# A change to a kernel

A Trainium2 kernel in raw Bass. Each change is traced through the code before it is run; then its result is given, and at the end why.

## The inputs

From the reference program:

~~~python
D_MODEL = 1024
BATCH = 1
SEQ = 128
DEPTH = 2
DEC_BATCH = 1
DEC_SEQ = 256
PAST_LEN = 128
GRID_W = 64
N_EVEN = (DEPTH + 1) // 2
N_ODD = DEPTH // 2
LRU_WIDTH = D_MODEL // 2
LRU_HEADS = 8
LRU_BLOCK = LRU_WIDTH // LRU_HEADS
LRU_C = 8.0
LRU_CONV = 4
SC_WIDTH = D_MODEL // 2
SC_CONV = 3
IN_WIDTH = 2 * LRU_WIDTH + 3 * SC_WIDTH
N_HEADS = 16
HEAD_DIM = D_MODEL // N_HEADS
WIN_R = 8
WIN_C = 16
Q_BLOCK = 128
D_FF = 2816
N_EXPERTS = 8
TOP_K = 2
EPS = 1e-6
NEG_INF = -1e30
kernel_name = "hybrid_diffusion_rglru_shortconv_natten_moe_step"
~~~

The reference program's inputs, by name, type and shape:

~~~text
x_prompt: float32 [1, 128, 1024]
x_sample: float32 [1, 256, 1024]
state_lru: float32 [1, 1, 2, 512]
cache_k: float32 [1, 1, 16, 128, 64]
cache_v: float32 [1, 1, 16, 128, 64]
c: float32 [1, 1024]
c_ctx: float32 [1024]
norm1_g: float32 [2, 1024]
norm2_g: float32 [2, 1024]
w_mod: float32 [2, 1024, 6144]
b_mod: float32 [2, 6144]
w_in: float32 [1, 1024, 2560]
lru_conv_w: float32 [1, 4, 512]
lru_conv_b: float32 [1, 512]
lru_wa: float32 [1, 2, 8, 64, 64]
lru_ba: float32 [1, 2, 512]
lru_wx: float32 [1, 2, 8, 64, 64]
lru_bx: float32 [1, 2, 512]
lru_lam: float32 [1, 2, 512]
sc_conv_w: float32 [1, 3, 512]
sc_conv_b: float32 [1, 512]
w_out: float32 [1, 1024, 1024]
ffn_w_gate: float32 [1, 1024, 2816]
ffn_w_up: float32 [1, 1024, 2816]
ffn_w_down: float32 [1, 2816, 1024]
w_qkv: float32 [1, 1024, 3072]
w_o: float32 [1, 1024, 1024]
rpb: float32 [1, 16, 15, 31]
w_router: float32 [1, 1024, 8]
moe_w_gate: float32 [1, 8, 1024, 2816]
moe_w_up: float32 [1, 8, 1024, 2816]
moe_w_down: float32 [1, 8, 2816, 1024]
final_g: float32 [1024]
~~~

## The kernel

This version passes the check below. Parts that the changes do not touch are left out, as marked.

~~~python
from contextlib import ExitStack
import numpy as np
import concourse.bass as bass
from concourse import mybir
F32 = mybir.dt.float32
F32R = mybir.dt.float32r
I32 = mybir.dt.int32
U32 = mybir.dt.uint32
ALU = mybir.AluOpType
ACT = mybir.ActivationFunctionType
AX_X = mybir.AxisListType.X
P = 128
D = 1024
KC = D // P
T_PROMPT, T_SAMPLE = 128, 256
TILES = (T_PROMPT + T_SAMPLE) // P
# ... lines 17 to 20 left out
LC = LRU_W // P
LRU_C = 8.0
D_FF = 2816
SF = 256
WIDTH = [SF] * (D_FF // SF - 1) + [SF // 2] * 2
# ... lines 26 to 28 left out
EXPERTS = 8
# ... lines 30 to 39 left out
COL = {}
def columns():
    at = 0
    for name, n in (("c", 8), ("c_ctx", 8), ("norm1", 16),
                    ("norm2", 16), ("conv_w", 16), ("conv_b", 4), ("ba", 8), ("bx", 8), ("lam", 8),
                    ("sc_w", 12), ("sc_b", 4), ("state", 8)):
        COL[name] = at
        at += n
    return at
N_COLS = columns()
assert N_COLS <= P
MODS = 6 * D
GROUP = 1024
# ... lines 53 to 59 stand in the diff
WORK = 18560
POOLED = SLOTS * SLOT + UNIT + WORK + 2 * KC * W
E_BLOCKS = [512] * (D_FF // 512) + [D_FF % 512]
BLOCK, E_UNIT = 6, 2048
GU_AT, DN_AT = [0, 4, 10, 16, 22, 28], [8, 14, 20, 26, 32, 34]
E_UNITS = {}
# ... lines 66 to 74 left out
ROUNDS_MAX = EXPERTS * TILES
LIST_ROW, LIST_N, LIST_LAST = ROUNDS_MAX, 2 * ROUNDS_MAX, 2 * ROUNDS_MAX + 1
def shape_constants():
    k = np.zeros((P, N_CONST), np.float32)
    p = np.arange(P)
    k[:, C_ID:C_ID + P] = np.eye(P)
    k[:, C_BEFORE:C_BEFORE + P] = p[:, None] < p[None, :]
    k[:, C_ONES:C_ONES + P] = 1.0
    q, w = ((P - 1 - p) % GRID_W)[:, None], np.arange(GRID_W)[None, :]
    start = np.clip(q - WIN_C // 2, 0, GRID_W - WIN_C)
# ... lines 85 to 93 stand in the diff
        at_ = slice(8 * (t - 1), 8 * t)
        k[:, C_EXP2:][:, at_] = np.arange(8)
        k[:, C_ROW2:][:, at_] = np.arange(8) * (P * TILES) + P * t
# ... lines 97 to 99 left out
def hybrid_step(nc, consts, x_prompt, x_sample, state_lru, cache_k, cache_v, c, c_ctx, norm1_g, norm2_g,
# ... lines 101 to 104 left out
    ctx = ExitStack()
    with ctx:
        def sb(name, shape, dt=F32):
# ... lines 108 to 116 stand in the diff
            work = first.enter_context(nc.sbuf_tensor("work", [P, WORK], F32))
            xn = first.enter_context(nc.sbuf_tensor("xn", [P, KC * W], F32))
            hn_t = first.enter_context(nc.sbuf_tensor("hn_t", [P, KC, W], F32))
        with ExitStack() as first:
            ring_split = first.enter_context(nc.sbuf_tensor("ring_split", [P, SLOTS, SLOT], F32R))
            extra_split = first.enter_context(nc.sbuf_tensor("extra_split", [P, UNIT], F32R))
            split = first.enter_context(nc.sbuf_tensor("split", [P, 2, 2, KC, 2 * SF], F32R))
            first.enter_context(nc.sbuf_tensor("after_split", [P, WORK - SPLIT], F32))
            hi_x = first.enter_context(nc.sbuf_tensor("hi_x", [P, KC * W], F32R))
            lo_x = first.enter_context(nc.sbuf_tensor("lo_x", [P, KC * W], F32R))
        with ExitStack() as first:
            e_raw = [first.enter_context(nc.sbuf_tensor(f"e_raw{n}", [P, BLOCK, E_UNIT], F32)) for n in range(2)]
            first.enter_context(nc.sbuf_tensor("under_hi", [P, BLOCK * E_UNIT], F32))
            xg = first.enter_context(nc.sbuf_tensor("xg", [P, D], F32))
            first.enter_context(nc.sbuf_tensor("under_x", [P, 2 * D], F32))
            y_out = first.enter_context(nc.sbuf_tensor("y_out", [P, D], F32))
            first.enter_context(nc.sbuf_tensor("under_h", [P, D + 160], F32))
            fin_b = first.enter_context(nc.sbuf_tensor("fin_b", [P, D], F32))
            got = first.enter_context(nc.sbuf_tensor("got", [P, 2, D], F32))
# ... lines 136 to 142 left out
        k_sb = sb("k_sb", [P, N_CONST])
# ... lines 144 to 152 left out
        zeros = route[:, 0:256]
        router = sb("router", [P, KC, EXPERTS])
        assert sum(WIDTH) == D_FF and STEPS % SLOTS == 0 and STEPS % 2 == 0
        def at(off, *dims):
            n = int(np.prod(dims))
            v = work[:, off:off + n]
            if len(dims) == 2:
                v = v.rearrange("p (a b) -> p a b", a=dims[0])
            if len(dims) == 3:
                v = v.rearrange("p (a b c) -> p a b c", a=dims[0], b=dims[1])
            return v
        ident = k_sb[:, C_ID:C_ID + P]
        before = k_sb[:, C_BEFORE:C_BEFORE + P]
        ones = k_sb[:, C_ONES:C_ONES + P]
        xn_tok = xn[:, 0:TILES * D].rearrange("p (t d) -> p t d", t=TILES)
# ... lines 168 to 200 left out
        vc = at(o + D, D)
        p_buf = mod_extra[:, 768:1920].rearrange("p (a b) -> p a b", a=3)
        pt_buf = at(o + 2 * D, 2, 384)
        kc_tok = at(o + 2 * D, D)
        k_out = v_tok[:, 2, :]
        sums = at(o + 3 * D, TILES, HEADS)
        nmx = at(o + 3 * D + 50, 2, 1)
        o_tok = [xn[:, D:2 * D], xn[:, 2 * D:3 * D]]
        assert o + 3 * D + 52 <= WORK
        ffn_buf = at(SPLIT, SF), at(SPLIT + SF, SF)
        hn_hi = hi_x[:, :].rearrange("p (k w) -> p k w", k=KC)
        hn_lo = lo_x[:, :].rearrange("p (k w) -> p k w", k=KC)
        last_row, no_extra, last_at = small[:, 16:17], small[:, 17:18], small[:, 18:24]
        last_hot = [vec_rows[:, 0, :], vec_rows[:, 1, :], cols[:, :]]
# ... lines 215 to 244 stand in the diff
            ("const", "x", "vec", "bd", "cache", "bias", "router"))
        s_vc, s_fin = sem("ld_vc"), sem("ld_fin")
        ring_full = [sem(f"ring_full{s}") for s in range(SLOTS)]
# ... lines 248 to 285 left out
        st_kv = sem("st_kv")
        bias_ok = sem("bias_ok")
        sc_ps, max_ok, p_ok, pt_ps, pt_ok, pv = (sem(n) for n in
# ... lines 289 to 299 stand in the diff
        collected = [sem(f"collected{t}") for t in range(TILES)]
        pos_ok, weights_ok, last_ok = sem("pos_ok"), sem("weights_ok"), sem("last_row_ok")
# ... lines 302 to 311 stand in the diff
        F_O = F_QKV + 6
        F_MOE = F_O + 2
        n_dma = [1] * F_FFN + [2] * STEPS + [1] * (F_MOE - F_QKV)
# ... lines 315 to 405 left out
        for kind, eng, of in (("x", "d", range(4)), ("c", "a", range(1)), ("gate", "a", range(16)), ("c", "a", range(1, 4)),
                              ("b", "a", range(4)), ("v", "d", range(4)), ("g", "a", range(4))):
# ... lines 408 to 410 left out
        for kind, m, _ in items:
# ... lines 412 to 417 left out
        for kind, m, eng in items:
# ... lines 419 to 438 left out
        def _(sp):
# ... lines 440 to 443 left out
            def mod_block(b):
                for n in (2 * b, 2 * b + 1):
                    if n >= 4:
                        sp.wait_ge(mod_used, n - 3)
                    wl, at_ = w_mod[b // 12].rearrange(kview, p=P), b % 12 * 512
# ... lines 449 to 499 left out
            def unit_fill(e, c):
                kind, j, n = E_UNITS[c]
                if kind == "down":
                    f0, nf = 4 * j + n * E_BLOCKS[j] // 256, E_BLOCKS[j] // 256
                    dst, src = by_f(raw(c)), wde[:, bass.ds(e, 1), f0:f0 + nf].rearrange("p e f d -> p (e f) d")
                else:
                    wt = wge if kind == "gate" else wue
                    dst = by_k(raw(c))
                    src = wt[:, bass.ds(e, 1), 4 * n:4 * n + 4, 512 * j:512 * j + E_BLOCKS[j]]\
                        .rearrange("p e k f -> p (e k) f")
                sp.dma_start(dst, src).then_inc(unit_full(c)[0], 16)
# ... lines 511 to 522 left out
            sp.wait_ge(route_ok, 1)
# ... lines 524 to 529 left out
            for t in range(TILES):
                sp.wait_ge(y_fin, t + 1)
                dst = y_prompt[0] if t == 0 else y_sample[0, (t - 1) * P:t * P, :]
                sp.dma_start(dst, finished(t)).then_inc(st_y, 16)
            sp.wait_ge(st_y, 16 * TILES)
        @block.gpsimd
        def _(pool):
            n_chain = [0]
            def ordered(ins):
                n_chain[0] += 1
                ins.then_inc(chain_p, 1)
                pool.wait_ge(chain_p, n_chain[0])
            pool.memset(cond, 0.0).then_inc(cond_zero, 1)
            pool.memset(zeros, 0.0).then_inc(zero_ok, 1)
# ... lines 544 to 548 left out
            for d in range(2):
                for g, wt in enumerate((lru_wa, lru_wx)):
                    for b in range(2):
                        dst = bd[64 * b:64 * b + 64, (2 * d + g) * LC:(2 * d + g + 1) * LC, 64 * b:64 * b + 64]
                        src = wt[0, d].rearrange("(c b) i j -> b i c j", b=2)[b]
                        pool.dma_start(dst, src).then_inc(s_bd, 16)
            pool.dma_start(router[:, :, :], w_router[0].rearrange("(k p) e -> p k e", p=P)).then_inc(s_router, 16)
            bias_rows = b_mod.rearrange("l f -> (l f)")
            for r in range(4):
                at_ = (3 * r + 2) * GROUP
                pool.dma_start(mod_bias, bias_rows[at_:at_ + GROUP].partition_broadcast(2)).then_inc(mod_bias_in, 16)
# ... lines 560 to 563 left out
                pool.dma_start(mod_rows[:, at_:at_ + GROUP], mod_row).then_inc(mod_stored, 16)
            pool.wait_ge(mod_taken, LAST_TAKE)
            for r in range(1, 4):
                c_ = slice(24 * r, 24 * r + 16)
                ins = pool.tensor_tensor(modv[:, c_, :], modv[:, c_, :],
                                         bias_cols[:, c_].unsqueeze(2).to_broadcast([P, 16, 2]), ALU.add)
# ... lines 570 to 596 stand in the diff
                for k in range(2):
                    ordered(pool.tensor_scalar((last_hot[t], got[:, 0, 0:P])[k], k_sb[:, C_IOTA + P:C_IOTA + 2 * P],
                                               last_at[:, 3 * k + t:3 * k + t + 1], w12[:, k, t:t + 1],
                                               ALU.is_equal, ALU.mult))
                ordered(pool.tensor_tensor(last_hot[t], last_hot[t], got[:, 0, 0:P], ALU.add))
# ... lines 602 to 623 stand in the diff
                    ordered(pool.tensor_scalar(v, v, w12[:, k, t:t + 1], None, ALU.mult))
                ordered(pool.tensor_tensor(a, a, b, ALU.add))
                ordered(pool.tensor_tensor(a, a, gate_b[:, min(t, 1), :], ALU.mult))
# ... lines 627 to 629 left out
        def _(act):
            n_chain = [0]
            def ordered(ins):
                n_chain[0] += 1
                ins.then_inc(chain_a, 1)
                act.wait_ge(chain_a, n_chain[0])
            act.dma_start(k_sb[:, :], consts).then_inc(s_const, 16)
# ... lines 637 to 651 left out
            for dst, src in rows:
                act.dma_start(dst, src).then_inc(s_vec, 16)
            act.wait_ge(cond_zero, 1)
            act.wait_ge(zero_ok, 1)
# ... lines 656 to 671 left out
            def mod_out(b):
# ... lines 673 to 675 left out
                act.activation(mod_part[:, b % 2, :], ps[:, 6 + b % 2, :], ACT.Copy).then_inc(mod_copied, 1)
# ... lines 677 to 693 left out
            def norm(n):
# ... lines 695 to 699 left out
                act.activation(xn_tok[:, 1, :], x[:, 1, :], ACT.Copy, scale=stats[:, n, 1:2]).then_inc(xn_act, 1)
# ... lines 701 to 722 left out
            def gate_in(n):
                at_ = (n // 2) * MODS + (3 * (n % 2) + 2) * D
# ... lines 725 to 748 left out
            for n, (kind, m, eng) in enumerate(items):
                if eng == "a":
# ... lines 751 to 755 left out
                    elif kind == "gate":
                        d, g, ch = m // 8, m // 4 % 2, m % 4
                        dst = (gr, gi)[g][d]
                        col = COL[("ba", "bx")[g]] + d * LC + ch
# ... lines 760 to 788 left out
            def tokens_high(n):
# ... lines 790 to 792 left out
                for t in range(TILES):
                    tok = columns_of(n, t)
                    act.activation(hn_hi[:, :, tok], hn_t[:, :, tok], ACT.Copy).then_inc(hx_hi, 1)
            act.wait_ge(y_ok, 2 * LC)
# ... lines 797 to 806 left out
            for j in range(STEPS):
                for k in range(TILES):
                    silu(k, j)
                    act.wait_ge(h_turned, TILES * j + k + 1)
                    act.activation(h_split[:, 0, 0:WIDTH[j] // P, :],
                                   ps[:, 1, 0:WIDTH[j]].rearrange("p (f t) -> p f t", t=P), ACT.Copy).then_inc(ht_hi, 1)
                    if k == 0:
# ... lines 814 to 816 left out
                        for f in range(WIDTH[j] // P):
                            act.activation(down_high(j)[:, f, :], down_raw(slot_of(F_FFN + j), j)[:, f, :],
                                           ACT.Copy).then_inc(down_hi, 1)
# ... lines 820 to 824 left out
            def high(raw, dst):
                act.activation(dst, raw, ACT.Copy).then_inc(qkv_hi, 1)
            for n in range(-4, 16):
                if n >= 0 and n % 2:
                    act.wait_ge(qk_ps, n + 1)
                    m = n % 8
                    if n < 8:
                        act.activation(kk_t[:, m, 0:W], ps[:, n % 6, 0:W], ACT.Copy).then_inc(qk_ok, 1)
# ... lines 833 to 843 left out
            for n in range(4):
# ... lines 845 to 850 left out
                if n == 1:
                    act.wait_ge(kt_ps, 1)
                    act.activation(k_out, ps[:, 6:8, :].rearrange("p a b -> p (a b)"), ACT.Copy).then_inc(kt_ok, 1)
# ... lines 854 to 863 left out
            def value_in(n):
                f, t = n // 3, n % 3
                act.wait_ge(v_ps, 6 * f + 3 + t + 1)
                act.activation(v_tok[:, t, f * 512:(f + 1) * 512], ps[:, n, :], ACT.Copy).then_inc(v_ok, 1)
            value_in(1)
            for u, (t, h) in enumerate(units):
# ... lines 870 to 873 left out
                if u == 4:
                    act.wait_ge(v_ok, 3)
                    act.wait_ge(v_dve_ok, 3)
# ... lines 877 to 883 left out
            norm(3)
            def unit_high(c, of_round):
# ... lines 886 to 910 stand in the diff
                    ins = act.activation(e_x[:, 0, 4 * hf:4 * hf + 4, :],
                                         ps[:, 6 + hf, :].rearrange("p (a b) -> p a b", a=4), ACT.Copy)
# ... lines 913 to 918 stand in the diff
                    act.wait_ge(e_used, i * ROUND + (USED_BASE + u + 1))
                    if u in AFTER_UP:
# ... lines 921 to 923 left out
                    if u in AFTER_TURN:
# ... lines 925 to 927 left out
                        act.activation(e_h[:, 0, 0:w // P, :], ps[:, up_bank(j), 0:w].rearrange("p (f t) -> p f t", t=P),
                                       ACT.Copy).then_inc(ht_hi, 1)
                    if u == TAKE_NEXT and is_last:
                        act.wait_ge(last_ps, 1)
                        act.activation(last_turned, ps[:, 6, 0:TILES * P], ACT.Copy).then_inc(last_t_ok, 1)
# ... lines 933 to 935 left out
                    if u == ROUND - 1:
                        act.wait_ge(y_free, i + 1)
# ... lines 938 to 953 left out
        def _(dve):
            n_chain = [0]
            def ordered(ins):
                n_chain[0] += 1
                ins.then_inc(chain_d, 1)
                dve.wait_ge(chain_d, n_chain[0])
            def col(name, n):
# ... lines 961 to 970 left out
            def norm(n):
# ... lines 972 to 975 left out
                dve.tensor_scalar(st, st, 1.0 / D, EPS, ALU.mult, ALU.add).then_inc(var_ok, 1)
                dve.wait_ge(std_ok, n + 1)
                dve.reciprocal(st, st).then_inc(rms_ok, 1)
                dve.wait_ge(rms_ok, n + 1)
                for t in (0, 2):
                    dve.tensor_scalar(xn_tok[:, t, :], x[:, t, :], stats[:, n, t:t + 1], None, ALU.mult).then_inc(xn_ok, 1)
                if n == 0:
# ... lines 983 to 988 left out
                    dve.tensor_tensor(modv[:, 0:16, :], ps[:, 5, 0:32].rearrange("p (m g) -> p m g", g=2),
                                      bias_cols[:, 0:16].unsqueeze(2).to_broadcast([P, 16, 2]), ALU.add).then_inc(mod_ok, 1)
# ... lines 991 to 1112 left out
            def tokens_low(n):
                dve.wait_ge(nt_done, (n + 1) * KC)
                for t in range(TILES):
                    tok = columns_of(n, t)
                    dve.wait_ge(hx_hi, (n - 1) * TILES + t + 1)
                    dve.tensor_tensor(hn_lo[:, :, tok], hn_t[:, :, tok], hn_hi[:, :, tok].bitcast(F32),
                                      ALU.subtract).then_inc(hx_lo, 1)
# ... lines 1120 to 1129 left out
            for j in range(STEPS):
                for k in range(TILES):
# ... lines 1132 to 1137 left out
                    dve.tensor_tensor(h_split[:, 1, 0:f_n, :], ps[:, 1, 0:WIDTH[j]].rearrange("p (f t) -> p f t", t=P),
                                      h_split[:, 0, 0:f_n, :].bitcast(F32), ALU.subtract).then_inc(ht_ok, 1)
                    if k == 0:
                        s = slot_of(F_FFN + j)
                        for f in range(f_n):
                            dve.wait_ge(down_hi, START[j] // P + f + 1)
                            dve.tensor_tensor(down_low(s, j)[:, f, :], down_raw(s, j)[:, f, :],
                                              down_high(j)[:, f, :].bitcast(F32), ALU.subtract).then_inc(down_lo, 1)
# ... lines 1146 to 1152 left out
            def low(raw, hi, dst, count):
                dve.wait_ge(qkv_hi, count)
                dve.tensor_tensor(dst, raw, hi.bitcast(F32), ALU.subtract).then_inc(qkv_lo, 1)
# ... lines 1156 to 1170 left out
            def value_in(n):
                f, t = n // 3, n % 3
                dve.wait_ge(v_ps, 6 * f + 3 + t + 1)
                dve.tensor_copy(v_tok[:, t, f * 512:(f + 1) * 512], ps[:, n, :]).then_inc(v_dve_ok, 1)
# ... lines 1175 to 1195 left out
            for u, (t, h) in enumerate(units):
# ... lines 1197 to 1200 left out
                dve.tensor_reduce(nmx[:, u % 2, :], ps[:, u % 2, 0:n], AX_X, ALU.max, negate=True).then_inc(max_ok, 1)
# ... lines 1202 to 1215 left out
            dve.wait_ge(st_kv, 32)
            residual(2, lambda t, hf: 3 * hf + t)
            norm(3)
# ... lines 1219 to 1316 stand in the diff
                    c_ = slice(4 * hf, 4 * hf + 4)
                    ins = dve.tensor_tensor(e_x[:, 1, c_, :], ps[:, 6 + hf, :].rearrange("p (a b) -> p a b", a=4),
# ... lines 1319 to 1324 stand in the diff
                        j = AFTER_UP[u]
                        w = E_BLOCKS[j]
                        dve.wait_ge(silu_ok, nth(i, j))
                        dve.tensor_tensor(hidden_buf[:, 0:w], hidden_buf[:, 0:w], ps[:, up_bank(j), 0:w],
                                          ALU.mult).then_inc(h_ok, 1)
                    if u in AFTER_TURN:
# ... lines 1331 to 1333 left out
                        dve.tensor_tensor(e_h[:, 1, 0:w // P, :], ps[:, up_bank(j), 0:w].rearrange("p (f t) -> p f t", t=P),
                                          e_h[:, 0, 0:w // P, :].bitcast(F32), ALU.subtract).then_inc(ht_ok, 1)
                    if u == TAKE_NEXT and not is_last:
                        turned_in(i + 2)
                    if u + BLOCK < ROUND or not is_last:
# ... lines 1339 to 1342 left out
            dve.wait_ge(e_used, last * ROUND + (USED_BASE + ROUND))
            dve.wait_ge(y_free, last + 1)
            dve.tensor_copy(y_out[:, 512:D], ps[:, 3, :]).then_inc(y_last, 1)
# ... lines 1346 to 1351 left out
            def finish(t):
                st = stats[:, 4, t:t + 1]
                dve.wait_ge(ssq_ok, 4 * TILES + t + 1)
                dve.tensor_scalar(st, st, 1.0 / D, EPS, ALU.mult, ALU.add).then_inc(var_ok, 1)
                dve.wait_ge(std_ok, 4 + t + 1)
                dve.reciprocal(st, st).then_inc(rms_ok, 1)
# ... lines 1358 to 1369 left out
        def _(pe):
# ... lines 1371 to 1489 left out
            def down_split(s, j, k):
                last = WIDTH[j] // P - 1
# ... lines 1492 to 1576 left out
            def turn_probs(u):
                if u < 2:
                    pe.wait_ge((v_dve_ok, v_ok)[u], 2)
# ... lines 1580 to 1585 left out
            def values(u):
                t, h = units[u]
                if u == 0:
                    pe.wait_ge(v_dve_ok, 3)
# ... lines 1590 to 1642 left out
            for n in range(6):
                t, hf = n // 2, n % 2
                for k in range(4):
# ... lines 1646 to 1671 stand in the diff
                    ins = turn(ps[:, 6 + c_ // 4, (c_ % 4) * P:(c_ % 4 + 1) * P], xg[:, c_ * P:(c_ + 1) * P])
                ins.then_inc(xg_turned, 1)
            def unit_gate_up(c):
                kind, j, n = E_UNITS[c]
                out = ps[:, gate_bank(j) if kind == "gate" else up_bank(j), 0:E_BLOCKS[j]]
                high, low = by_k(high_part(c)), by_k(low_part(c))
                for kk in range(4):
                    ci = 4 * n + kk
                    for m, (xt, wt) in enumerate(((0, high), (0, low), (1, high))):
# ... lines 1681 to 1683 left out
            def unit_down(c):
# ... lines 1685 to 1687 left out
                for ff in range(nf):
                    f = n * nf + ff
                    for m, (part, wt) in enumerate(((0, high), (0, low), (1, high))):
                        for hf in range(2):
                            ins = pe.matmul(ps[:, 2 + hf, :], e_h[:, part, f, :],
                                            wt[:, ff, hf * 512:(hf + 1) * 512],
                                            start=(j == 0 and f == 0 and m == 0),
# ... lines 1695 to 1700 stand in the diff
                for u in range(ROUND):
                    kind, j, n = E_UNITS[u]
                    pe.wait_ge(lo_ok, i * ROUND + (SPLIT_BASE + u + 1))
                    if kind == "down" and n == 0:
# ... lines 1705 to 1707 left out
                    ins = unit_down(u) if kind == "down" else unit_gate_up(u)
# ... lines 1709 to 1747 left out
    for i, shape in enumerate(_OUTS):
# ... lines 1749 to 1752 left out
~~~

## The check

Each version is built for the chip and then run in the instruction-level simulator with its race detector on. The run must end, and the outputs must be finite and agree with the reference within bounds. A version can fail by a data race, a semaphore race, a deadlock, NaN or inf, wrong values, a read of memory that it has not written, or a refusal by the build. The simulator fills memory that was never written with NaN and refuses most reads of bytes that still belong to an earlier tile. The race detector takes semaphore waits and drains, with what follows from them, as order. Queue order serves between TensorE's matmuls and transposes, except in the row-tile case below; on another engine it does not order a compute instruction's write after an earlier compute instruction's read, whatever the distance. It also counts as data races, when nothing orders them, two engines on one PSUM bank and 32-partition quadrant, reads included; two matmuls from different row tiles of one tiling mode into one bank and quadrant; and two Pool instructions in which different Q7 cores both read or both write the same 16 partitions, the cores being counted from each operand's start partition. A wait on an engine's compute instruction covers its earlier compute instructions. Most reads of SBUF or PSUM bytes last written under another tensor's name are refused, padding included.

## Change 1, to the kernel above

~~~diff
--- before.py
+++ after.py
@@ -53,7 +53,7 @@
 MOD_BLOCKS = 2 * MODS // 512
 LAST_TAKE = 11
 C_ID, C_BEFORE, C_ONES, C_MASK, C_NEG, C_IOTA = 0, 128, 256, 384, 448, 512
-C_TOKEN, C_EXP, C_ROW = C_IOTA + 384, C_IOTA + 387, C_IOTA + 395
+C_EXP, C_ROW = C_IOTA + 2 * P, C_IOTA + 2 * P + 8
 C_EXP2, C_ROW2 = C_ROW + 8, C_ROW + 24
 C_SUM = C_ROW2 + 16
 N_CONST = C_SUM + 2
@@ -85,9 +85,7 @@
     inside = (w >= start) & (w < start + WIN_C)
     k[:, C_MASK:C_MASK + GRID_W] = inside
     k[:, C_NEG:C_NEG + GRID_W] = np.where(inside, 0.0, NEG)
-    k[:, C_IOTA:C_IOTA + 384] = np.arange(384)
-    for t in range(TILES):
-        k[:, C_TOKEN + t] = p + P * t
+    k[:, C_IOTA:C_IOTA + 2 * P] = np.arange(2 * P)
     k[:, C_EXP:C_EXP + 8] = np.arange(8)
     k[:, C_ROW:C_ROW + 8] = np.arange(8) * (P * TILES)
     for t in range(1, TILES):
@@ -108,9 +106,8 @@
             return ctx.enter_context(nc.sbuf_tensor(name, shape, dt))
         def sem(name):
             return ctx.enter_context(nc.semaphore(name))
-        hn_rows = nc.dram_tensor("hn_rows", (P * TILES, D), F32, kind="Internal").ap()
         mod_rows = nc.dram_tensor("mod_rows", (2, 2 * MODS), F32, kind="Internal").ap()
-        y_rows = nc.dram_tensor("y_rows", (EXPERTS * P * TILES + P, D), F32, kind="Internal").ap()
+        e_rows = nc.dram_tensor("e_rows", (EXPERTS * P * TILES + P, D), F32, kind="Internal").ap()
         with ExitStack() as first:
             ring = first.enter_context(nc.sbuf_tensor("ring", [P, SLOTS, SLOT], F32))
             mod_extra = first.enter_context(nc.sbuf_tensor("mod_extra", [P, UNIT], F32))
@@ -215,30 +212,25 @@
         last_turned = xg[:, 0:TILES * P]
         def finished(t):
             return e_raw[0][:, t, 0:D]
-        slot_hot = split[:, 1].rearrange("p h k f -> p (h k f)")[:, 0:2 * TILES * 384]\
-            .rearrange("p (e t s) -> p e t s", e=2, t=TILES)
         def routing(off, *dims):
             v = route[:, off:off + int(np.prod(dims))]
             return v.rearrange("p (a b) -> p a b", a=dims[0]) if len(dims) == 2 else v
-        lg, m8, oh1, oh2, mask, rank, rankm, rk_e, pick = (routing(24 * n, TILES, EXPERTS) for n in range(9))
+        lg, m8, oh1, oh2, mask, rk_e = (routing(24 * n, TILES, EXPERTS) for n in range(6))
+        oh12, picked = routing(48, 2 * TILES, EXPERTS), routing(144, 2 * TILES, EXPERTS)
         w12 = routing(216, 2, TILES)
         e12 = routing(222, 2, TILES)
-        pos_f = routing(228, 2, TILES)
-        dv = routing(234, TILES)
-        cnt_f = routing(237, EXPERTS)
-        idx_f = routing(248, 24)
+        pos_f, pos_y, apart, within = (routing(228 + 6 * n, 2 * TILES) for n in range(4))
+        dv = routing(252, TILES)
+        cnt_f = routing(256, EXPERTS)
         hidden_buf = k_sb[:, C_BEFORE:C_BEFORE + 512]
-        assert C_BEFORE + 512 <= C_TOKEN
+        assert C_BEFORE + 512 <= C_IOTA + P
         more = EXPERTS * (TILES - 1)
-        taken, pick_e = at(12288, more, more), at(12288 + more * more, more, more)
-        o = 12288 + 2 * more * more
-        flag, upto, place, list_e, list_row, idx_s, idx_x = (at(o + more * n, more) for n in range(7))
+        taken, pick_e = (got[:, n, 0:more * more].rearrange("p (a b) -> p a b", a=more) for n in range(2))
+        flag, upto, place, list_e, list_row = (got[:, 0, more * (more + n):more * (more + n + 1)] for n in range(5))
         h_split = sb("h_split", [P, 2, 2, P], F32R)
-        token_ids = sb("token_ids", [P, TILES, 2], F32R)
         i8 = sb("i8", [P, TILES, 8], U32)
         pos_i = sb("pos_i", [P, 6], U32)
-        idx_all = sb("idx_all", [P, ROUNDS_MAX + 1], U32)
-        idx_now = sb("idx_now", [P, 1], U32)
+        pos_back = sb("pos_back", [P, 6], U32)
         over = sb("over", [1, 2 * ROUNDS_MAX + 2], I32)
         ps = ctx.enter_context(nc.psum_tensor("ps", [P, 8, 512], F32))
         s_const, s_x, s_vec, s_bd, s_cache, s_bias, s_router = (sem("ld_" + n) for n in
@@ -289,11 +281,10 @@
             ("score_ps", "max_ok", "exp_ok", "prob_turned", "prob_t_ok", "pv_done"))
         on_ok, ot_ps = sem("output_scaled"), sem("output_turned")
         o_ok = sem("o_ok")
-        hk_ps, hk_ok, hk_st = sem("hn_tok_ps"), sem("hn_tok_ok"), sem("hn_tok_stored")
+        hk_ps, hk_ok = sem("hn_tok_ps"), sem("hn_tok_ok")
         lg_ps, mask_ok, rk_ps, rk_ok = sem("logit_ps"), sem("mask_ok"), sem("rank_ps"), sem("rank_ok")
-        hot_ok, hot_used, route_ok = sem("hot_ok"), sem("hot_used"), sem("route_ok")
-        idx_ok, gathered, xg_turned, xgt_d, xgt_a = (sem(n) for n in
-            ("idx_ok", "gathered", "xg_turned", "xg_t_dve", "xg_t_act"))
+        route_ok, scattered, back_ok = sem("route_ok"), sem("rows_scattered"), sem("pos_back_ok")
+        gathered, xg_turned, xgt_d, xgt_a = (sem(n) for n in ("gathered", "xg_turned", "xg_t_dve", "xg_t_act"))
         e_full = [*mod_full, *ring_full, *down_full, sem("unit_full_a"), sem("unit_full_b")]
         e_used = down_used
         y_a, y_st, y_free = sem("y_taken"), sem("y_stored"), sem("y_free")
@@ -302,10 +293,10 @@
         last_hot_ok, last_ps, last_t_ok = sem("last_hot_ok"), sem("last_hot_turned"), sem("last_turned_ok")
         y_last, fin_ps, summed = sem("last_result_ok"), sem("last_product"), sem("others_added")
         y_fin, st_y = sem("y_fin"), sem("st_y")
-        v_dve_ok, hk_dve, top_ok, y_ok = sem("v_dve_ok"), sem("hn_tok_dve"), sem("top_ok"), sem("mixer_y_ok")
+        v_dve_ok, top_ok, y_ok = sem("v_dve_ok"), sem("top_ok"), sem("mixer_y_ok")
         qk_dve = sem("qk_dve_ok")
         exp_v, st_r, pool_go = sem("gate_exp"), sem("state_rows"), sem("pool_go")
-        zero_ok, y_zero = sem("zero_ok"), sem("y_rows_zeroed")
+        zero_ok, rows_zero = sem("zero_ok"), sem("rows_zeroed")
         chain_d, chain_a, chain_p = sem("dve_order"), sem("act_order"), sem("pool_order")
         F_IN, F_OUT, F_FFN = 0, 5, 7
         F_QKV = F_FFN + STEPS
@@ -570,27 +561,27 @@
             ins.then_inc(mod_ok, 1)
             pool.wait_ge(zero_ok, 1)
             pool.wait_ge(h_turned, 2 * TILES)
-            busy = [y_rows[(e * TILES + (e < EXPERTS - 1)) * P:(e + 1) * TILES * P, :] for e in range(EXPERTS)]
-            for dst in (*busy, y_rows[EXPERTS * TILES * P:, :]):
+            slots = [e_rows[e * TILES * P:(e + 1) * TILES * P, :] for e in range(EXPERTS)]
+            for dst in (*slots, e_rows[EXPERTS * TILES * P:, :]):
                 dst = dst.rearrange("(p r) (q f) -> p (r q) f", p=P, f=256)
-                pool.dma_start(dst, zeros.unsqueeze(1).to_broadcast([P, dst.shape[1], 256])).then_inc(y_zero, 16)
+                pool.dma_start(dst, zeros.unsqueeze(1).to_broadcast([P, dst.shape[1], 256])).then_inc(rows_zero, 16)
             pool.wait_ge(s_bias, 16 * 2 * HEADS)
             outside = k_sb[:, C_NEG:C_NEG + GRID_W].unsqueeze(1).to_broadcast([P, HEADS * 6, GRID_W])
             pool.tensor_tensor(bias, bias, outside, ALU.add).then_inc(bias_ok, 1)
+            pool.wait_ge(rows_zero, 16 * (EXPERTS + 1))
+            pool.wait_ge(pos_ok, 1)
+            for t in range(TILES):
+                pool.wait_ge(hk_ok, 2 * (t + 1))
+                for k in range(2):
+                    pool.indirect_dma_start(
+                        out=e_rows, out_offset=bass.IndirectOffsetOnAxis(ap=pos_i[:, 3 * k + t:3 * k + t + 1], axis=0),
+                        in_=xn_tok[:, t, :], in_offset=None,
+                    ).then_inc(scattered, 16)
+            pool.wait_ge(scattered, 16 * 2 * TILES)
+            pool.dma_start(xg[:, :], e_rows[0:P, :]).then_inc(gathered, 16)
+            pool.sem_inc(y_free, 1)
             pool.wait_ge(route_ok, 1)
-            pool.wait_ge(hk_st, 16 * TILES)
             last = pool.value_load(over[0:1, LIST_LAST:LIST_LAST + 1], min_val=EXPERTS - 1, max_val=ROUNDS_MAX - 1)
-            def gather(col, count):
-                pool.tensor_copy(idx_now[:, 0:1], idx_all[:, col]).then_inc(idx_ok, 1)
-                pool.wait_ge(idx_ok, count)
-                pool.sem_inc(pool_go, 1)
-                pool.indirect_dma_start(
-                    out=xg[:, :], out_offset=None, in_=hn_rows,
-                    in_offset=bass.IndirectOffsetOnAxis(ap=idx_now[:, 0:1], axis=0),
-                ).then_inc(gathered, 16)
-            gather(slice(0, 1), 1)
-            pool.wait_ge(y_zero, 16 * (EXPERTS + 1))
-            pool.sem_inc(y_free, 1)
             pool.wait_ge(last_ok, 1)
             pool.wait_ge(weights_ok, 1)
             for t in range(TILES):
@@ -602,22 +593,25 @@
             pool.sem_inc(last_hot_ok, 1)
             with pool.Fori(0, last) as i:
                 row = pool.value_load(over[0:1, bass.ds(i + LIST_ROW, 1)], min_val=0, max_val=EXPERTS * P * TILES - P)
+                row_next = pool.value_load(over[0:1, bass.ds(i + (LIST_ROW + 1), 1)], min_val=0,
+                                           max_val=EXPERTS * P * TILES - P)
                 pool.wait_ge(gathered, i * 16 + 16)
                 pool.wait_ge(xg_turned, i + 1)
-                gather(bass.ds(i + 1, 1), i + 2)
+                pool.sem_inc(pool_go, 1)
+                pool.dma_start(xg[:, :], e_rows[bass.ds(row_next, P), :]).then_inc(gathered, 16)
                 pool.wait_ge(y_a, i * 2 + 4)
                 pool.sem_inc(pool_go, 1)
-                pool.dma_start(y_rows[bass.ds(row, P), :], y_out[:, :]).then_inc(y_st, 16)
+                pool.dma_start(e_rows[bass.ds(row, P), :], y_out[:, :]).then_inc(y_st, 16)
                 pool.wait_ge(y_st, i * 16 + 16)
                 pool.sem_inc(y_free, 1)
-            pool.wait_ge(pos_ok, 1)
+            pool.wait_ge(back_ok, 1)
             pool.wait_ge(gb_ok, 32 * 4)
             for t in range(TILES):
                 a, b = got[:, 0, :], got[:, 1, :]
                 for k in range(2):
                     pool.indirect_dma_start(
-                        out=got[:, k, :], out_offset=None, in_=y_rows,
-                        in_offset=bass.IndirectOffsetOnAxis(ap=pos_i[:, 3 * k + t:3 * k + t + 1], axis=0),
+                        out=got[:, k, :], out_offset=None, in_=e_rows,
+                        in_offset=bass.IndirectOffsetOnAxis(ap=pos_back[:, 3 * k + t:3 * k + t + 1], axis=0),
                     ).then_inc(collected[t], 16)
                 pool.wait_ge(collected[t], 16 * 2)
                 for k, v in enumerate((a, b)):
@@ -886,25 +880,18 @@
                 at_, value = unit_full(c)
                 act.wait_ge(at_, of_round * (16 * SLOT_FILLS) + value)
                 act.activation(high_part(c), raw(c), ACT.Copy).then_inc(hi_ok, 1)
-            for u in range(2):
+            for u in range(4):
                 unit_high(u, 0)
             for n in range(6):
-                if n % 2:
-                    act.wait_ge(hk_ps, n + 1)
-                    t, hf = n // 2, n % 2
-                    act.activation(xn_tok[:, t, hf * 512:(hf + 1) * 512], ps[:, n, :], ACT.Copy).then_inc(hk_ok, 1)
-                    act.wait_ge(hk_ok, t + 1)
-                    act.wait_ge(hk_dve, t + 1)
-                    act.dma_start(hn_rows[t * P:(t + 1) * P, :], xn_tok[:, t, :]).then_inc(hk_st, 16)
-            act.wait_ge(hk_st, 16 * TILES)
+                act.wait_ge(hk_ps, n + 1)
+                t, hf = n // 2, n % 2
+                act.activation(xn_tok[:, t, hf * 512:(hf + 1) * 512], ps[:, n, :], ACT.Copy).then_inc(hk_ok, 1)
             act.dma_start(fin_b[:, :], final_g.partition_broadcast(P)).then_inc(s_fin, 16)
+            for u in range(4, BLOCK):
+                unit_high(u, 0)
             act.wait_ge(top_ok, 1)
             act.activation(dv, dv, ACT.Exp).then_inc(exp_v, 1)
             gate_in(3)
-            act.wait_ge(route_ok, 1)
-            for u in range(2, BLOCK):
-                unit_high(u, 0)
-            last = act.value_load(over[0:1, LIST_LAST:LIST_LAST + 1], min_val=EXPERTS - 1, max_val=ROUNDS_MAX - 1)
             def turned_in(count):
                 act.wait_ge(xg_turned, count)
                 for hf in range(2):
@@ -913,6 +900,8 @@
                 ins.then_inc(xgt_a, 1)
             turned_in(1)
             act.sem_inc(y_a, 2)
+            act.wait_ge(route_ok, 1)
+            last = act.value_load(over[0:1, LIST_LAST:LIST_LAST + 1], min_val=EXPERTS - 1, max_val=ROUNDS_MAX - 1)
             def one_round(i, is_last):
                 act.activation(small[0:1, 24:25], k_sb[0:1, 0:1], ACT.Silu)
                 for u in range(ROUND):
@@ -1219,98 +1208,57 @@
             def unit_low(c, of_round):
                 dve.wait_ge(hi_ok, of_round * ROUND + (SPLIT_BASE + c + 1))
                 dve.tensor_tensor(low_part(c), raw(c), high_part(c).bitcast(F32), ALU.subtract).then_inc(lo_ok, 1)
-            for u in range(2):
+            for u in range(4):
                 unit_low(u, 0)
-            for n in range(0, 6, 2):
-                dve.wait_ge(hk_ps, n + 1)
-                t, hf = n // 2, n % 2
-                dve.tensor_copy(xn_tok[:, t, hf * 512:(hf + 1) * 512], ps[:, n, :]).then_inc(hk_dve, 1)
             dve.wait_ge(lg_ps, 1)
-            dve.wait_ge(y_zero, 16 * (EXPERTS + 1))
+            dve.wait_ge(rows_zero, 16 * (EXPERTS + 1))
             ordered(dve.tensor_copy(lg, ps[:, 6, 0:24].rearrange("p (t e) -> p t e", t=TILES)))
             for t in range(TILES):
                 ordered(dve.max(m8[:, t, :], lg[:, t, :]))
                 ordered(dve.max_index(i8[:, t, :], m8[:, t, :], lg[:, t, :]))
             dve.tensor_tensor(dv, m8[:, :, 1], m8[:, :, 0], ALU.subtract).then_inc(top_ok, 1)
-            experts = k_sb[:, C_EXP:C_EXP + 8].unsqueeze(1).to_broadcast([P, TILES, EXPERTS])
-            for k, oh in enumerate((oh1, oh2)):
-                ordered(dve.tensor_copy(e12[:, k, :], i8[:, :, k]))
-                ordered(dve.tensor_tensor(oh, experts, e12[:, k, :].unsqueeze(2).to_broadcast([P, TILES, EXPERTS]),
-                                          ALU.is_equal))
+            ordered(dve.tensor_copy(e12, i8[:, :, 0:2].rearrange("p t k -> p k t")))
+            ordered(dve.tensor_tensor(oh12, k_sb[:, C_EXP:C_EXP + 8].unsqueeze(1).to_broadcast([P, 2 * TILES, EXPERTS]),
+                                      e12.rearrange("p k t -> p (k t)").unsqueeze(2)
+                                      .to_broadcast([P, 2 * TILES, EXPERTS]), ALU.is_equal))
             dve.tensor_tensor(mask, oh1, oh2, ALU.add).then_inc(mask_ok, 1)
             dve.wait_ge(rk_ps, 1)
-            ordered(dve.tensor_copy(rank, ps[:, 7, 0:24].rearrange("p (t e) -> p t e", t=TILES)))
-            dve.tensor_copy(token_ids[:, :, :], k_sb[:, C_TOKEN:C_TOKEN + TILES].unsqueeze(2)
-                            .to_broadcast([P, TILES, 2]))
-            dve.tensor_copy(cnt_f, ps[:, 7, 24:32]).then_inc(rk_ok, 1)
-            ordered(dve.scalar_tensor_tensor(out=rankm, in0=rank, scalar=1.0, in1=mask, op0=ALU.add, op1=ALU.mult))
-            ordered(dve.tensor_scalar(rankm, rankm, -1.0, None, ALU.add))
-            for e in range(EXPERTS):
-                if e >= 2:
-                    dve.wait_ge(hot_used, e - 1)
-                for t in range(TILES):
-                    dve.tensor_scalar(slot_hot[:, e % 2, t, :], k_sb[:, C_IOTA:C_IOTA + 384], rankm[:, t, e:e + 1],
-                                      None, ALU.is_equal).then_inc(hot_ok, 1)
-                if e == 2:
-                    rows_e = k_sb[:, C_ROW:C_ROW + 8].unsqueeze(1).to_broadcast([P, TILES, EXPERTS])
-                    ordered(dve.tensor_tensor(rk_e, rank, rows_e, ALU.add))
-                if e in (3, 4):
-                    k, oh = e - 3, (oh1, oh2)[e - 3]
-                    ordered(dve.tensor_tensor(pick, oh, rk_e, ALU.mult))
-                    ordered(dve.tensor_reduce(pos_f[:, k, :], pick, AX_X, ALU.add))
-                if e == 5:
-                    dve.wait_ge(rk_ok, 1)
-                    ordered(dve.memset(over[:, :], 0))
-                    for t in range(TILES - 1):
-                        ordered(dve.tensor_scalar(flag[:, 8 * t:8 * t + 8], cnt_f, P * (t + 1) + 0.5, None, ALU.is_gt))
-                    ordered(dve.tensor_tensor_scan(upto, ones[:, 0:more], flag, 0.0, ALU.mult, ALU.add))
-                    ordered(dve.scalar_tensor_tensor(out=place, in0=upto, scalar=float(EXPERTS), in1=flag,
-                                                     op0=ALU.add, op1=ALU.mult))
-                    ordered(dve.tensor_scalar(place, place, -1.0, None, ALU.add))
-                    nth_round = k_sb[:, C_IOTA + EXPERTS:C_IOTA + ROUNDS_MAX]
-                    ordered(dve.tensor_tensor(taken, place.unsqueeze(1).to_broadcast([P, more, more]),
-                                              nth_round.unsqueeze(2).to_broadcast([P, more, more]), ALU.is_equal))
-                if e in (6, 7):
-                    at_, to = ((C_EXP2, list_e), (C_ROW2, list_row))[e - 6]
-                    ordered(dve.tensor_tensor(pick_e, taken, k_sb[:, at_:at_ + more].unsqueeze(1)
-                                              .to_broadcast([P, more, more]), ALU.mult))
-                    ordered(dve.tensor_reduce(to, pick_e, AX_X, ALU.add))
-                if e == 7:
-                    ordered(dve.tensor_copy(over[0:1, 0:EXPERTS], k_sb[0:1, C_EXP:C_EXP + 8]))
-                    ordered(dve.tensor_copy(over[0:1, EXPERTS:ROUNDS_MAX], list_e[0:1, :]))
-                    ordered(dve.tensor_copy(over[0:1, LIST_ROW:LIST_ROW + 8], k_sb[0:1, C_ROW:C_ROW + 8]))
-                    ordered(dve.tensor_copy(over[0:1, LIST_ROW + 8:LIST_N], list_row[0:1, :]))
-                    ordered(dve.tensor_scalar(over[0:1, LIST_N:LIST_N + 1], upto[0:1, more - 1:more], float(EXPERTS), None,
-                                              ALU.add))
-                    ordered(dve.tensor_scalar(over[0:1, LIST_LAST:LIST_LAST + 1], upto[0:1, more - 1:more],
-                                              float(EXPERTS - 1), None, ALU.add))
-                    n_extra = upto[:, more - 1:more]
-                    ordered(dve.scalar_tensor_tensor(out=flag, in0=k_sb[:, C_IOTA + 1:C_IOTA + 1 + more], scalar=n_extra,
-                                                     in1=list_row, op0=ALU.is_equal, op1=ALU.mult))
-                    ordered(dve.tensor_reduce(last_row, flag, AX_X, ALU.add))
-                    ordered(dve.tensor_scalar(no_extra, n_extra, 0.5, float((EXPERTS - 1) * TILES * P), ALU.is_lt, ALU.mult))
-                    ordered(dve.tensor_tensor(last_row, last_row, no_extra, ALU.add))
-                    ordered(dve.tensor_scalar(last_row, last_row, -float(P), None, ALU.add))
-                    dve.tensor_scalar(last_at, pos_f.rearrange("p k t -> p (k t)"), last_row, None,
-                                      ALU.subtract).then_inc(last_ok, 1)
-                    ordered(dve.memset(idx_all[:, :], 0))
-            dve.wait_ge(hot_used, EXPERTS)
-            ordered(dve.tensor_copy(idx_f, ps[:, 7, 64:112:2]))
-            by_chunk = idx_f.rearrange("p (e c) -> p c e", c=TILES)
-            ordered(dve.tensor_copy(idx_all[:, 0:EXPERTS], by_chunk[:, 0, :]))
-            ordered(dve.tensor_copy(idx_s.rearrange("p (c e) -> p c e", e=EXPERTS), by_chunk[:, 1:TILES, :]))
-            ordered(dve.tensor_tensor(pick_e, taken, idx_s.unsqueeze(1).to_broadcast([P, more, more]), ALU.mult))
-            ordered(dve.tensor_reduce(idx_x, pick_e, AX_X, ALU.add))
-            ordered(dve.tensor_copy(idx_all[:, EXPERTS:ROUNDS_MAX], idx_x))
+            dve.tensor_copy(cnt_f, ps[:, 7, 24:32])
+            ordered(dve.tensor_tensor(rk_e, ps[:, 7, 0:24].rearrange("p (t e) -> p t e", t=TILES),
+                                      k_sb[:, C_ROW:C_ROW + 8].unsqueeze(1).to_broadcast([P, TILES, EXPERTS]), ALU.add))
+            for k, oh in enumerate((oh1, oh2)):
+                ordered(dve.tensor_tensor(picked[:, 3 * k:3 * k + 3, :], oh, rk_e, ALU.mult))
+            ordered(dve.tensor_reduce(pos_f, picked, AX_X, ALU.add))
+            dve.tensor_copy(pos_i[:, :], pos_f).then_inc(pos_ok, 1)
+            dve.wait_ge(hk_ps, 2 * TILES)
+            ordered(dve.memset(over[:, :], 0))
+            for t in range(TILES - 1):
+                ordered(dve.tensor_scalar(flag[:, 8 * t:8 * t + 8], cnt_f, P * (t + 1) + 0.5, None, ALU.is_gt))
+            ordered(dve.tensor_tensor_scan(upto, ones[:, 0:more], flag, 0.0, ALU.mult, ALU.add))
+            ordered(dve.scalar_tensor_tensor(out=place, in0=upto, scalar=float(EXPERTS), in1=flag,
+                                             op0=ALU.add, op1=ALU.mult))
+            ordered(dve.tensor_scalar(place, place, -1.0, None, ALU.add))
+            nth_round = k_sb[:, C_IOTA + EXPERTS:C_IOTA + ROUNDS_MAX]
+            ordered(dve.tensor_tensor(taken, place.unsqueeze(1).to_broadcast([P, more, more]),
+                                      nth_round.unsqueeze(2).to_broadcast([P, more, more]), ALU.is_equal))
+            for at_, to in ((C_EXP2, list_e), (C_ROW2, list_row)):
+                ordered(dve.tensor_tensor(pick_e, taken, k_sb[:, at_:at_ + more].unsqueeze(1)
+                                          .to_broadcast([P, more, more]), ALU.mult))
+                ordered(dve.tensor_reduce(to, pick_e, AX_X, ALU.add))
+            ordered(dve.tensor_copy(over[0:1, 0:EXPERTS], k_sb[0:1, C_EXP:C_EXP + 8]))
+            ordered(dve.tensor_copy(over[0:1, EXPERTS:ROUNDS_MAX], list_e[0:1, :]))
+            ordered(dve.tensor_copy(over[0:1, LIST_ROW:LIST_ROW + 8], k_sb[0:1, C_ROW:C_ROW + 8]))
+            ordered(dve.tensor_copy(over[0:1, LIST_ROW + 8:LIST_N], list_row[0:1, :]))
+            ordered(dve.tensor_scalar(over[0:1, LIST_N:LIST_N + 1], upto[0:1, more - 1:more], float(EXPERTS), None,
+                                      ALU.add))
+            ordered(dve.tensor_scalar(over[0:1, LIST_LAST:LIST_LAST + 1], upto[0:1, more - 1:more],
+                                      float(EXPERTS - 1), None, ALU.add))
+            n_extra = upto[:, more - 1:more]
+            ordered(dve.scalar_tensor_tensor(out=flag, in0=k_sb[:, C_IOTA + 1:C_IOTA + 1 + more], scalar=n_extra,
+                                             in1=list_row, op0=ALU.is_equal, op1=ALU.mult))
             dve.sem_inc(route_ok, 1)
-            dve.tensor_copy(pos_i[:, :], pos_f.rearrange("p k t -> p (k t)")).then_inc(pos_ok, 1)
-            dve.wait_ge(exp_v, 1)
-            ordered(dve.tensor_scalar(w12[:, 0, :], dv, 1.0, None, ALU.add))
-            ordered(dve.reciprocal(w12[:, 0, :], w12[:, 0, :]))
-            dve.tensor_tensor(w12[:, 1, :], w12[:, 0, :], dv, ALU.mult).then_inc(weights_ok, 1)
-            for u in range(2, BLOCK):
+            for u in range(4, BLOCK):
                 unit_low(u, 0)
-            last = dve.value_load(over[0:1, LIST_LAST:LIST_LAST + 1], min_val=EXPERTS - 1, max_val=ROUNDS_MAX - 1)
             def turned_in(count):
                 dve.wait_ge(xgt_a, count)
                 for hf in range(2):
@@ -1319,6 +1267,25 @@
                                             e_x[:, 0, c_, :].bitcast(F32), ALU.subtract)
                 ins.then_inc(xgt_d, 1)
             turned_in(1)
+            ordered(dve.tensor_reduce(last_row, flag, AX_X, ALU.add))
+            ordered(dve.tensor_scalar(no_extra, n_extra, 0.5, float((EXPERTS - 1) * TILES * P), ALU.is_lt, ALU.mult))
+            ordered(dve.tensor_tensor(last_row, last_row, no_extra, ALU.add))
+            ordered(dve.tensor_scalar(last_row, last_row, -float(P), None, ALU.add))
+            ordered(dve.tensor_scalar(last_at, pos_f, last_row, None, ALU.subtract))
+            ordered(dve.tensor_scalar(within, last_at, float(P), None, ALU.is_ge))
+            ordered(dve.scalar_tensor_tensor(out=within, in0=last_at, scalar=float(2 * P), in1=within,
+                                             op0=ALU.is_lt, op1=ALU.mult))
+            ordered(dve.scalar_tensor_tensor(out=apart, in0=pos_f, scalar=-float(EXPERTS * TILES * P), in1=within,
+                                             op0=ALU.add, op1=ALU.mult))
+            ordered(dve.tensor_tensor(pos_y, pos_f, apart, ALU.subtract))
+            dve.tensor_copy(pos_back[:, :], pos_y).then_inc(back_ok, 1)
+            dve.wait_ge(exp_v, 1)
+            ordered(dve.tensor_scalar(w12[:, 0, :], dv, 1.0, None, ALU.add))
+            ordered(dve.reciprocal(w12[:, 0, :], w12[:, 0, :]))
+            ordered(dve.tensor_tensor(w12[:, 1, :], w12[:, 0, :], dv, ALU.mult))
+            dve.sem_inc(last_ok, 1)
+            dve.sem_inc(weights_ok, 1)
+            last = dve.value_load(over[0:1, LIST_LAST:LIST_LAST + 1], min_val=EXPERTS - 1, max_val=ROUNDS_MAX - 1)
             def one_round(i, is_last):
                 for u in range(ROUND):
                     if u in AFTER_UP:
@@ -1646,26 +1613,14 @@
                     ins = turn(ps[:, n, k * P:(k + 1) * P], hn_t[:, 4 * hf + k, TOK[t]:TOK[t] + P])
                 ins.then_inc(hk_ps, 1)
             pe.wait_ge(mask_ok, 1)
-            for t in range(TILES):
-                for b in range(t + 1):
-                    pe.matmul(ps[:, 7, t * 8:(t + 1) * 8], before if b == t else ones, mask[:, b, :],
-                              start=(b == 0), stop=(b == t))
+            marks = mask.rearrange("p t e -> p (t e)")
+            pe.matmul(ps[:, 7, 0:24], before, marks, start=True, stop=False)
+            pe.matmul(ps[:, 7, 8:24], ones, marks[:, 0:16], start=False, stop=False)
+            pe.matmul(ps[:, 7, 16:24], ones, marks[:, 0:8], start=False, stop=True)
             for b in range(TILES):
                 ins = pe.matmul(ps[:, 7, 24:32], ones, mask[:, b, :], start=(b == 0), stop=(b == TILES - 1))
             ins.then_inc(rk_ps, 1)
-            pe.wait_ge(rk_ok, 1)
-            for e in range(EXPERTS):
-                pe.wait_ge(hot_ok, TILES * (e + 1))
-                for ch in range(TILES):
-                    for t in range(ch, TILES):
-                        o = 64 + 2 * (TILES * e + ch)
-                        ins = pe.matmul(ps[:, 7, o:o + 2], slot_hot[:, e % 2, t, ch * P:(ch + 1) * P],
-                                        token_ids[:, t, :],
-                                        start=(t == ch), stop=(t == TILES - 1))
-                ins.then_inc(hot_used, 1)
-            pe.wait_ge(hk_dve, 3)
-            pe.wait_ge(hk_ok, 3)
-            pe.wait_ge(route_ok, 1)
+            pe.wait_ge(hk_ok, 2 * TILES)
             def turn_gathered(count):
                 pe.wait_ge(gathered, count)
                 for c_ in range(KC):
@@ -1695,6 +1650,7 @@
                                             stop=(j == len(E_BLOCKS) - 1 and f == 2 * nf - 1 and m == 2))
                 return ins
             turn_gathered(16)
+            pe.wait_ge(route_ok, 1)
             last = pe.value_load(over[0:1, LIST_LAST:LIST_LAST + 1], min_val=EXPERTS - 1, max_val=ROUNDS_MAX - 1)
             def one_round(i, is_last):
                 pe.wait_ge(xgt_d, i + 1)
~~~

### Trace

1. Hunks in order.
- Constants: `C_TOKEN` goes, iota shrinks to 256 columns, `C_EXP, C_ROW` move.
- DRAM: `hn_rows` goes, `y_rows` becomes `e_rows`, holding both expert inputs and results.
- Routing: offsets in `route` change. `taken`, `pick_e` and the lists move from `work` to `got`. `token_ids`, `idx_all` and `idx_now` go; `pos_back` comes.
- Semaphores: `hk_st`, `hk_dve`, `hot_*` and `idx_ok` go; `scattered` and `back_ok` come.
- Pool: zeroes all rows, makes six indirect scatters, loads `xg` plainly.
- ACT: copies all six turned banks, splits units 0..3 then 4..5, moves `turned_in(1)` before `route_ok`.
- DVE: routing without `slot_hot`, with a late tail for `pos_back` and the weights.
- PE: rank matmuls merged, one-hot matmuls gone.

2. Constant columns: iota 512..767, `C_EXP`=768, `C_ROW`=776, `C_EXP2`=784, `C_ROW2`=800, `C_SUM`=816, `N_CONST`=818. `hidden_buf` is 128..639, and the assert gives 640 <= 640. Iota 640..767 survives for `last_hot`. The low iota is last read by the `flag` product before `dve.sem_inc(route_ok, 1)`, and ACT waits for `route_ok` before the rounds write `hidden_buf`.

3. `route` map: lg 0, m8 24, oh1 48, oh2 72, mask 96, rk_e 120, picked 144..191, w12 216, e12 222, pos_f 228, pos_y 234, apart 240, within 246, dv 252..254, cnt_f 256..263. There is no overlap, and the old map reached 272. `oh12` at 48..95 is exactly oh1 then oh2, in the order k, t of `e12`. The zero DMAs read columns 0..255, and DVE waits `rows_zero` for 16*9 before writing `lg`.

4. Are the merged ranks right? `before` times all marks into columns 0..23 with start=True clears the bits of bank 7 and sets those columns. `ones` times marks 0..15 adds tile 0 to tile 1 and tile 1 to tile 2. `ones` times marks 0..7 adds tile 0 to tile 2. The sums are complete. The count matmul's start clears the bits again but not the data, as the Trainium skill's PSUM page states, and nothing adds to 0..23 afterwards. Columns 0..15 never receive stop=True; that page gives `last_mm` no effect.

5. Positions: `rk_e` = rank + 384e, with one PSUM input. `picked` keeps one entry per row, and the reduction gives [P, 6]. `cnt_f` is issued without a wait, but later `ordered` waits cover it before `flag` reads it. `pos_i` is copied from completed `pos_f`.

6. Where does `got` lie? The third stack gives 24576+12288+1024+2048+1024+1184+1024 = 43168, ending at 45216. `hn_t` is the last tensor of the first stack, so `got` presumably lies over it; W itself is left out. DVE writes `over` and `flag` only after `dve.wait_ge(hk_ps, 2 * TILES)`, the sixth and last turn of `hn_t`. The router product is earlier PE work, announced by `lg_ps`. Every list is written under `got` before it is read. `fin_b` is filled after ACT's n=5 wait on `hk_ps` 6.

7. List sizes: `more`=16, `taken` is 256 of 1024 columns, and the five lists occupy 256..335 of `got[:, 0]`. Pool overwrites `got[:, 0, 0:P]` only after `last_ok` and `weights_ok`, both raised after DVE's chained tail.

8. Scatter. Pool waits `rows_zero` 144, `pos_ok` 1, then `hk_ok` 2, 4, 6. ACT's increments match two halves per tile, so the source tile is whole. Do two tokens share a row? Rank is exclusive within an expert over all tiles, and a token's two experts differ. Thus all 768 destinations differ, within one DMA and across the six. The DMA page warns about repeated destination indices; none repeat. The six DMAs are mutually unordered, which is harmless at true addresses. A detector treating an indirect output as the whole tensor would object, but nothing printed says so.

9. The scatters' semaphore is waited only at its full total, 96. Then `xg` loads `e_rows[0:P]`, ordered after every scatter. Does an `xg` or `y_out` write hit live data? `y_out` may overlay the scattered tokens, but `y_free` rises after the wait for 96. Older `work` readers are covered by `pos_ok`, `hk_ok` and DVE's earlier `st_kv` wait.

10. Rounds in place. Trip 0 waits `gathered` 16 and `xg_turned` 1, reads the rows of list entry 1, then writes entry 0's rows after `y_a` 4. Entry 0's read is already complete. Trip 8 reads entry 9 and writes entry 8; these are different 128-row chunks. Trip last-1 reads the last entry, which no DMA rewrites. Each write is awaited at `y_st` i*16+16. In-flight reads and writes therefore touch disjoint chunks.

11. Combination. The last round goes through the last product, so its rows in `e_rows` still hold inputs. `last_at` = pos - (last_row - 128), so 128 <= last_at < 256 marks them. `apart` = (pos - 3072) * within, giving pos_y = 3072, a zeroed row never scattered into. Other positions stay. With no extra round, `no_extra` supplies 2688, expert 7's first chunk. Repeated sources in a gather are allowed. Empty slots are zero, hence finite.

12. Banks. ACT alone reads 0..5, each after its turn. PE's `turn_gathered` writes 6 and 7 after `gathered`, which follows `pos_ok`, hence after DVE's reads of `lg`, ranks and counts. PE waits `hk_ok` 6 before the rounds use low banks. The removed `hk_dve` had only DVE's copies to cover.

13. Split buffers. `under_hi` is 24576..36863, six units. Units 2..5 waited for `route_ok` because of `slot_hot` and lists in `work`; both users are gone. ACT's `norm(3)` follows DVE's residual and the attention projection, which come after the readers of the old contents.

14. Deadlock? DVE needs highs 0..3, ACT needs their fills; SP's lines before `route_ok` are left out, though the first fills need no list. Pool needs `pos_ok`, which precedes `hk_ps` 6 on DVE. PE produces `hk_ps` before waiting for `mask_ok`. ACT's `turned_in(1)` needs `xg_turned`, which needs only pool's load. DVE raises `route_ok` before units 4, 5 and `xgt_a`. No cycle appears.

15. `pool_go` loses one increment before the loop (old 1, then 2 per trip; now 2 per trip). No printed line waits on it. A hidden waiter expecting the old count could hang, so this stays open.

16. Tail sequencing: `w12` is chained before `sem_inc(weights_ok)`, and `exp_v` comes from ACT before its `turned_in`. `back_ok` is attached to the `pos_back` copy and awaited before the final gathers.

17. Weighing: no printed line yields a fault. The riskiest new access is the group of unordered scatters into `e_rows`, closed by distinct positions and `pool.wait_ge(scattered, 16 * 2 * TILES)`. Residual risks are conservative handling of indirect writes, the `pool_go` count and unseen SP fills. The forecast is a pass.

Verdict before the run: it passes the check (chance of passing: 73 in 100).

### Result

The version passed the check. It also gave the right result on a Trainium2 chip.

## Why change 1 passed

A near version failed with a data race:

~~~text
PsumBankConflict: PSUM bank conflict (core 0): PE WRITE(ps) and the earlier DVE READ(ps) both use PSUM bank 7, partitions 0-31, and nothing orders them: the earlier instruction is DVE instruction #503 and engine PE is only synchronized with DVE instructions through #502.
Prior Instruction I-3223 : DVE TensorCopy wait:S[hn_tok_ps]>=6 out=[dt.float32@route_set+256:[[288, 128], [1, 8]]] in=[dt.float32@ps_set+3608:[[4096, 128], [1, 8]]]  update:S[dve_order]++1
[cut]
~~~

From that version to this one (the hunks that bear on the fault; 7 others are left out):

~~~diff
--- before.py
+++ after.py
@@ -1225,4 +1224,5 @@
             dve.tensor_tensor(mask, oh1, oh2, ALU.add).then_inc(mask_ok, 1)
             dve.wait_ge(rk_ps, 1)
+            dve.tensor_copy(cnt_f, ps[:, 7, 24:32])
             ordered(dve.tensor_tensor(rk_e, ps[:, 7, 0:24].rearrange("p (t e) -> p t e", t=TILES),
                                       k_sb[:, C_ROW:C_ROW + 8].unsqueeze(1).to_broadcast([P, TILES, EXPERTS]), ALU.add))
@@ -1232,5 +1232,4 @@
             dve.tensor_copy(pos_i[:, :], pos_f).then_inc(pos_ok, 1)
             dve.wait_ge(hk_ps, 2 * TILES)
-            ordered(dve.tensor_copy(cnt_f, ps[:, 7, 24:32]))
             ordered(dve.memset(over[:, :], 0))
             for t in range(TILES - 1):
~~~

The tightest place is PSUM bank 7. PE's `turn_gathered(16)` writes it through `ps[:, 6 + c_ // 4, ...]` for `c_` 4 to 7. Before those writes PE waits for `hk_ok`, which ACT raises, and for `gathered`, whose chain runs back through Pool's plain load and the scatters to `pool.wait_ge(pos_ok, 1)`. Only DVE work up to the `pos_i` copy is therefore ordered before those writes. Here `dve.tensor_copy(cnt_f, ps[:, 7, 24:32])` stands right after `dve.wait_ge(rk_ps, 1)`, before that copy. By the check's stated rule that a wait on an engine's compute instruction covers its earlier compute instructions, `pos_ok` covers it.

In the near version the same read stood after `.then_inc(pos_ok, 1)`, behind `dve.wait_ge(hk_ps, 2 * TILES)`. The message names that read, with wait `hn_tok_ps>=6`, as DVE #503, and says PE is synchronized only through #502. #502 is likely the `pos_i` copy, and the PE write is likely `turn_gathered`; the printed part shows neither. The bank and quadrant rule is in the message and in the Trainium skill's PSUM page.

The single `e_rows` holds because each trip loads the next list entry, writes the current one, and the 768 token destinations differ.

The trace in hindsight. The forecast was right. Step 12 decided it: bank 7 is written "after `gathered`, which follows `pos_ok`, hence after DVE's reads of `lg`, ranks and counts". Step 5 had noted that `cnt_f` has no wait of its own, but step 17 did not rank it as the riskiest access. Recounted: `got` spans 43168 to 45216, `scattered` ends at 96, and the lists fill columns 256 to 335.

The pass settles for the simulator step 8's doubt about indirect outputs, step 15's `pool_go` count, and the unseen fills in step 14. Step 6 presumed the overlay of `hn_t`, since W is left out. Step 13 rested on left-out residual and projection lines.

To carry over. When a PSUM read is moved or an engine's start signal is made earlier, check that the read is issued no later than the compute instruction of its engine whose semaphore begins the chain to the next writer of that bank.
